# A change to a kernel

A Trainium2 kernel in raw Bass. Each change is traced through the code before it is run; then its result is given, and at the end why.

## The inputs

From the reference program:

~~~python
D_MODEL = 1024
BATCH = 1
SEQ = 256
DEPTH = 1
DEC_BATCH = 1
DEC_SEQ = 512
PAST_LEN = 128
D_REC = 512
N_REC_HEADS = 8
REC_HEAD = D_REC // N_REC_HEADS
CONV_W = 4
CONV_LEFT = 2
LRU_C = 8.0
D_SGU = 512
N_SGU_HEADS = 8
SGU_HEAD = D_SGU // N_SGU_HEADS
CHUNK = 128
D_MIX = D_REC + D_SGU
D_IN = 2 * D_REC + 2 * D_SGU
N_GROUPS = 4
N_EXP_PER_GROUP = 4
N_EXPERTS = N_GROUPS * N_EXP_PER_GROUP
TOP_K = 2
D_EXPERT = 512
D_PLE = 256
EPS = 1e-6
kernel_name = "hymba_style_rglru_sgu_hiermoe_encoder"
~~~

The reference program's inputs, by name, type and shape:

~~~text
x_prompt: float32 [1, 256, 1024]
x_sample: float32 [1, 512, 1024]
p_prompt: float32 [1, 1, 256, 256]
p_sample: float32 [1, 1, 512, 256]
g_mix: float32 [1, 1024]
w_in: float32 [1, 1024, 2048]
conv_w: float32 [1, 4, 512]
conv_b: float32 [1, 512]
lru_w_a: float32 [1, 2, 8, 64, 64]
lru_b_a: float32 [1, 2, 512]
lru_w_x: float32 [1, 2, 8, 64, 64]
lru_b_x: float32 [1, 2, 512]
lru_lambda: float32 [1, 2, 512]
sgu_ln_g: float32 [1, 512]
sgu_ln_b: float32 [1, 512]
sgu_w_s: float32 [1, 8, 128, 128]
sgu_b_s: float32 [1, 8, 128]
g_rec_out: float32 [1, 512]
g_sgu_out: float32 [1, 512]
w_out: float32 [1, 1024, 1024]
g_ffn: float32 [1, 1024]
w_router_group: float32 [1, 1024, 4]
b_router_group: float32 [1, 4]
w_router_expert: float32 [1, 1024, 16]
b_router_expert: float32 [1, 16]
w_exp_gate: float32 [1, 16, 1024, 512]
w_exp_up: float32 [1, 16, 1024, 512]
w_exp_down: float32 [1, 16, 512, 1024]
g_ple: float32 [1, 1024]
w_ple_gate: float32 [1, 1024, 1024]
w_ple_proj: float32 [1, 256, 1024]
g_final: float32 [1024]
~~~

## The kernel

This version passes the check below. Parts that the changes do not touch are left out, as marked.

~~~python
from contextlib import ExitStack
import concourse.bass as bass
from concourse import mybir
F32 = mybir.dt.float32
F32R = mybir.dt.float32r
BF16 = mybir.dt.bfloat16
I32 = mybir.dt.int32
ALU = mybir.AluOpType
ACT = mybir.ActivationFunctionType
AX = mybir.AxisListType
P = 128
D = 1024
KD = D // P
NPROMPT, NSAMPLE = 256, 512
NTOK = NPROMPT + NSAMPLE
NT = NTOK // P
SEGS = [(0, NPROMPT), (NPROMPT, NSAMPLE)]
DR = 512
C4 = DR // P
NH = 8
HD = DR // NH
NG, NEG = 4, 4
NE = NG * NEG
DE = 512
F4 = DE // P
DPLE = 256
EPS = 1e-6
CAP = 160
CAP2 = CAP - P
NO_ROWS = 4
FEW = 96
MAX_OVER = 2 * NTOK // CAP
NROUND = NE + MAX_OVER
NSLOT = NROUND * CAP
CLASSES = (128, 160)
NYG = 4
MASKED = -3.0e38
CONV_W, CONV_B, B_A, B_X, LAM, G_REC, G_SGU, B_S = 0, 16, 20, 28, 36, 44, 48, 52
NPAR = 60
def hybrid_encoder_kernel(nc, x_prompt, x_sample, p_prompt, p_sample, g_mix, w_in, conv_w, conv_b, lru_w_a,
# ... lines 41 to 44 left out
    n2_dram = nc.dram_tensor("n2_scratch", (NTOK, D), F32, kind="Internal").ap()
    y_dram = nc.dram_tensor("y_scratch", (NSLOT, D), F32, kind="Internal").ap()
    def token_rows(prompt, sample, i):
        src, at = (prompt, i) if i < 2 else (sample, i - 2)
        return src[at * P:(at + 1) * P, :]
    with ExitStack() as ctx:
        def sb(name, shape, dt=F32):
            return ctx.enter_context(nc.sbuf_tensor(name, shape, dt))
        def sem(name):
            return ctx.enter_context(nc.semaphore(name))
        big_at = [(nc.sbuf_usable_end - 4 * (6 * 4096 + 3 * NT * D + 5 * NTOK + C4 * NTOK + NH * P)) // 32 * 32]
        def region(name, shape):
            at = big_at[0]
            big_at[0] += 4 * shape[1] * (shape[2] if len(shape) > 2 else 1)
            return (nc.alloc_sbuf_tensor_at(name, shape, F32, offset=at),
                    nc.alloc_sbuf_tensor_at(name + "_r", shape, F32R, offset=at))
# ... lines 61 to 64 left out
        regR, regRR = region("regR", [P, 5 * NTOK])
        regX, regXR = region("regX", [P, C4 * NTOK])
        wsT, wsTR = region("wsT", [P, NH, P])
        def slot3(s):
            return ring[:, s, :].rearrange("p (k n) -> p k n", k=KD)
        early = ring[:, 5, :]
# ... lines 71 to 80 left out
        SPLIT = {"xr": (0, 1), "v": (2, 3), "u": (4, 0), "gr": (1, 2), "wo0": (3, 4), "wo1": (0, 1), "pg0": (1, 4), "pg1": (2, 5)}
        n3T_hi, n3T_lo = (regTR[:, 0:4 * D].rearrange("p (b a k t) -> p b a k t", b=2, a=2, k=KD)[:, :, a] for a in range(2))
        yg_buf = [regT[:, 4 * D:5 * D], regT[:, 5 * D:6 * D], regX[:, NT * DPLE:NT * DPLE + D],
                  wsT[:, :, :].rearrange("p h t -> p (h t)")]
        n2T_buf = regR[:, 0:2 * D].rearrange("p (b k t) -> p b k t", b=2, k=KD)
        ntok = regN[:, :].rearrange("p (i d) -> p i d", i=NT)
        v_tm = regN[:, 0:NT * DR].rearrange("p (i d) -> p i d", i=NT)
        u_tm = regN[:, NT * DR:2 * NT * DR].rearrange("p (i d) -> p i d", i=NT)
        gr = regN[:, 0:C4 * NTOK].rearrange("p (c t) -> p c t", c=C4)
        TR, TI, A0, TT, HF = (regR[:, j * NTOK:(j + 1) * NTOK] for j in range(5))
        xc = regX[:, :].rearrange("p (c t) -> p c t", c=C4)
        ident = sb("ident", [P, P])
        zeros = sb("zeros", [P, 512])
        ones = sb("ones", [P, 2])
        gB = sb("gB", [P, D])
        par_rows = regR[0:NPAR, 0:P]
        chan = sb("chan", [P, NPAR])
        wr = sb("wr", [P, KD, NG + NE])
        br = sb("br", [P, NG + NE])
        tri = sb("tri", [P, P], BF16)
        onesb = sb("onesb", [P, P], BF16)
# ... lines 102 to 123 left out
        def tiny(n):
            at = taken[0]
            taken[0] += n
            assert taken[0] <= 400
            return small[:, at:at + n]
# ... lines 129 to 158 left out
        def down_part(par, f, j):
            return ring[:, moe_slots(par)[2], f * D + j * 512:f * D + (j + 1) * 512]
        def down_low(par, f, j):
            return ringR[:, moe_slots(par)[2], f * D + j * 512:f * D + (j + 1) * 512]
        bank = [ctx.enter_context(nc.psum_tensor(f"bank{b}", [P, 512], F32)) for b in range(8)]
        x_in = [sem(f"x_in{i}") for i in range(NT)]
        ring_in = [sem(f"ring_in{s}") for s in range(6)]
        par_in = sem("par_in")
        wbd_in, ws_in, ln_in, wr_in, gB_in = sem("wbd_in"), sem("ws_in"), sem("ln_in"), sem("wr_in"), sem("gB_in")
        consts = sem("consts")
        filled = sem("filled")
        act_drained = sem("act_drained")
        dve_drained = sem("dve_drained")
        act_seq, dve_seq, pool_seq = sem("act_seq"), sem("dve_seq"), sem("pool_seq")
        sumsq_done, rstd_done, norm_done = sem("sumsq_done"), sem("rstd_done"), sem("norm_done")
        ln_var, ln_rstd, v_ready = sem("ln_var"), sem("ln_rstd"), sem("v_ready")
        zeroed = sem("zeroed")
        halves_ready, exp_lam, decay_ready = sem("halves_ready"), sem("exp_lam"), sem("decay_ready")
        rec_exp, rec_m2, rec_mult = sem("rec_exp"), sem("rec_m2"), sem("rec_mult")
        scan_part, rec_sum = sem("scan_part"), sem("rec_sum")
# ... lines 179 to 198 left out
        tlo_full, thi_full = sem("tlo_full"), sem("thi_full")
        ylo_drained, yhi_drained = sem("ylo_drained"), sem("yhi_drained")
        y_stored = [sem("y_stored0"), sem("y_stored1")]
        yg_in = [sem(f"yg_in{b}") for b in range(NYG)]
        p_in = sem("p_in")
        moe_added = sem("moe_added")
        gF_in, pgm_done = sem("gF_in"), sem("pgm_done")
        fin_sumsq, fin_rstd, fin_norm = sem("fin_sumsq"), sem("fin_rstd"), sem("fin_norm")
        stored = sem("stored")
        groups = [(f"nT{i}{j}", "dve") for i in range(NT) for j in range(2)]
        groups += [("par", "dve")]
        groups += [(f"xr{c}{s}", "dve") for c in range(C4) for s in range(2)]
        groups += [(f"wsT{j}", "act") for j in range(2)]
        fillers = [[f"v{2 * j + a}" for a in range(2)] for j in range(3)]
        fillers += [[f"u{2 * j + a}" for a in range(2)] for j in range(3)]
        gates_right = [f"gr{c}{s}" for c in range(C4) for s in range(2)]
        fillers += [[f"mix{hh}" for hh in range(NH)] + gates_right[:4], gates_right[4:]]
        for unit in range(8):
            groups += [(f"gate{unit}{g}{s}", "act") for g in range(2) for s in range(2)]
            groups += [(x, "dve" if x[:3] == "mix" else "act") for x in fillers[unit]]
        ys_order = [(c, s) for s in range(2) for c in range(C4)]
# ... lines 220 to 235 left out
        drain_count, seen = {}, {"act": 0, "dve": 0}
# ... lines 237 to 239 left out
        NGROUP = len(groups)
# ... lines 241 to 253 left out
        drainer = dict(allgroups)
        def ps(name):
            return bank[number[name] % 8]
        def wait_full(eng, name):
            eng.wait_ge(filled, number[name] + 1)
        def wait_drained(eng, name):
            eng.wait_ge(act_drained if drainer[name] == "act" else dve_drained, drain_count[name])
        def wait_bank(pe, name):
            n = number[name]
            if n >= 8 and not NGROUP <= n < NGROUP + 8:
                wait_drained(pe, allgroups[n - 8][0])
        class Chain:
            def __init__(self, eng, s):
                self.eng, self.sem, self.n = eng, s, 0
            def post(self, ins):
                self.n += 1
                ins.then_inc(self.sem, 1)
            def link(self, ins):
                self.post(ins)
                self.eng.wait_ge(self.sem, self.n)
        ssum, rstd = tiny(6 * 3), tiny(6 * 3)
# ... lines 275 to 278 left out
        nlam, lab, lexp, lden, ls, ls2, lpoly, sp = (tiny(8) for _ in range(8))
# ... lines 280 to 283 left out
        def tiny(n):
            at = taken[0] - first
            taken[0] += n
            assert at + n <= 5 * NTOK - 2900
            return regR[:, 2900 + at:2900 + at + n]
# ... lines 289 to 306 left out
        T_NUM, T_EXP, T_COUNT = 0, 1, 16
        def yg(n):
            return yg_buf[n % NYG]
        def added_at(step):
            return {-2: (0, 1), -1: ()}.get(step, (step + 2,) if step + 2 < NT else ())
        def moe_slots(par):
            return (1, 2, 3) if par == 0 else (4, 5, 0)
        QW = 1024
        def split_high(act, unit, loads=16):
            lo, hi = SPLIT[unit]
            act.wait_ge(ring_in[lo], loads)
            for q in range(4):
                c = slice(q * QW, (q + 1) * QW)
                nc.scalar.activation(ringR[:, hi, c], ring[:, lo, c], ACT.Copy).then_inc(hi_ready[unit], 1)
        def split_low(eng, engine, unit):
            lo, hi = SPLIT[unit]
            for q in range(4):
                c = slice(q * QW, (q + 1) * QW)
                eng.wait_ge(hi_ready[unit], q + 1)
                engine.tensor_tensor(ringR[:, lo, c], ring[:, lo, c], ringR[:, hi, c].bitcast(F32), ALU.subtract).then_inc(lo_ready[unit], 1)
        def both_parts(unit):
            return tuple(ringR[:, s, :].rearrange("p (k n) -> p k n", k=KD) for s in reversed(SPLIT[unit]))
        before = {0: 2, 1: 1, 2: 1, 3: 1, 4: 1, 5: 0}
        block = ctx.enter_context(nc.Block())
        @block.sync
        def _(sp):
            for i in range(NT):
                sp.dma_start(h[:, i, :], token_rows(x_prompt, x_sample, i)).then_inc(x_in[i], 16)
                if i == 0:
                    sp.dma_start(gB[:], g_mix[0].partition_broadcast(P)).then_inc(gB_in, 16)
            def load_in(s, col):
                sp.dma_start(slot3(s), w_in[:, col:col + DR].rearrange("(k p) n -> p k n", p=P)).then_inc(ring_in[s], 16)
            rows = lambda w, pat, **kw: w.rearrange(pat, **kw)
            for at_row, src in ((CONV_W, rows(conv_w, "k (c p) -> (k c) p", p=P)), (CONV_B, rows(conv_b, "o (c p) -> (o c) p", p=P)),
                                (B_A, rows(lru_b_a, "d (c p) -> (d c) p", p=P)), (B_X, rows(lru_b_x, "d (c p) -> (d c) p", p=P)),
                                (LAM, rows(lru_lambda, "d (c p) -> (d c) p", p=P)), (G_REC, rows(g_rec_out, "o (c p) -> (o c) p", p=P)),
                                (G_SGU, rows(g_sgu_out, "o (c p) -> (o c) p", p=P)), (B_S, sgu_b_s)):
                sp.dma_start(par_rows[at_row:at_row + src.shape[0], :], src).then_inc(par_in, 16)
            load_in(0, 0)
            sp.wait_ge(consts, 1)
            for g, src in enumerate((lru_w_a, lru_w_x)):
                for d in range(2):
                    for half in range(2):
                        lo = half * HD
                        dst = wbd[lo:lo + HD, (d * 2 + g) * C4 * P:(d * 2 + g + 1) * C4 * P].rearrange("i (c j) -> i c j", c=C4)[:, :, lo:lo + HD]
                        sp.dma_start(dst, src[d].rearrange("(c s) i j -> s i c j", s=2)[half]).then_inc(wbd_in, 16)
            sp.dma_start(w_s, sgu_w_s.rearrange("h t s -> t h s")).then_inc(ws_in, 16)
            load_in(2, 3 * DR)
            sp.dma_start(ln_g, sgu_ln_g[0].partition_broadcast(P)).then_inc(ln_in, 16)
            sp.dma_start(ln_b, sgu_ln_b[0].partition_broadcast(P)).then_inc(ln_in, 16)
            load_in(4, 2 * DR)
            sp.dma_start(wr[:, :, 0:NG], w_router_group.rearrange("(k p) n -> p k n", p=P)).then_inc(wr_in, 16)
            sp.dma_start(wr[:, :, NG:], w_router_expert.rearrange("(k p) n -> p k n", p=P)).then_inc(wr_in, 16)
            sp.dma_start(br[:, 0:NG], b_router_group[0].partition_broadcast(P)).then_inc(wr_in, 16)
            sp.dma_start(br[:, NG:], b_router_expert[0].partition_broadcast(P)).then_inc(wr_in, 16)
            wait_full(sp, f"xr{C4 - 1}1")
            load_in(1, DR)
            sp.wait_ge(consts, 16)
# ... lines 365 to 375 left out
            for i in range(NT):
                sp.dma_start(p_tm[:, i, :], token_rows(p_prompt, p_sample, i)).then_inc(p_in, 16)
            for j, (s, last) in enumerate(((3, "v5"), (0, "u5"))):
                wait_full(sp, last)
                sp.dma_start(slot3(s), w_out[:, j * 512:(j + 1) * 512].rearrange("(k p) n -> p k n", p=P)).then_inc(ring_in[s], 16)
            wait_full(sp, f"gr{C4 - 1}1")
            for i in range(NT):
                sp.dma_start(h[:, i, :], token_rows(x_prompt, x_sample, i)).then_inc(x_in[i], 16)
            def load_weights(s, src, e, waits):
                for sm, value in waits:
                    sp.wait_ge(sm, value)
                w = src[bass.ds(e, 1), :, :].rearrange("a r n -> (a r) n")
                dst = ring[:, s, :].rearrange("p (k n) -> p k n", k=F4) if src is w_exp_down else slot3(s)
                sp.dma_start(dst, w.rearrange("(k p) n -> p k n", p=P)).then_inc(ring_in[s], 16)
            def load_expert(par, e, waits):
                for s, src, wait in zip(moe_slots(par), (w_exp_gate, w_exp_up, w_exp_down), waits):
                    load_weights(s, src, e, wait)
# ... lines 393 to 415 left out
            for a, s in enumerate((1, 2)):
                sp.dma_start(slot3(s), w_ple_gate[:, a * 512:(a + 1) * 512].rearrange("(k p) n -> p k n", p=P)).then_inc(ring_in[s], 16)
            sp.wait_ge(yhi_full, NE - 1)
            sp.wait_ge(thi_full, NE - 1)
            sp.dma_start(ring[:, 3, 0:2 * D].rearrange("p (k n) -> p k n", k=2),
                         w_ple_proj.rearrange("(k p) n -> p k n", p=P)).then_inc(ring_in[3], 16)
            for i in range(NT):
                sp.wait_ge(fin_norm, i + 1)
# ... lines 424 to 454 left out
            def rstd_of(src, dst, n, scale, out_sem):
                ch.link(nc.gpsimd.tensor_scalar(src, src, scale, EPS, ALU.mult, ALU.add))
                nc.gpsimd.tensor_tensor(dst, src, nhalf[:, 0:n], ALU.pow).then_inc(out_sem, 1)
            def norm_rstd(k, tiles=range(NT)):
                for i in tiles:
                    pool.wait_ge(sumsq_done, k * NT + i + 1)
                    a = k * NT + i
                    rstd_of(ssum[:, a:a + 1], rstd[:, a:a + 1], 1, 1.0 / D, rstd_done)
# ... lines 463 to 478 left out
                def rows(n):
                    nc.gpsimd.indirect_dma_start(moe["xg", par][0:n, :], None, n2_dram,
                                                 bass.IndirectOffsetOnAxis(ap=ids[0:n, :], axis=0)).then_inc(gathered[par], 16)
                def further_rows(n):
                    nc.gpsimd.indirect_dma_start(moe["xg2", par][0:n, :], None, n2_dram,
                                                 bass.IndirectOffsetOnAxis(ap=ids2[0:n, :], axis=0)).then_inc(gathered[par], 16)
# ... lines 485 to 496 left out
            def count_of(r):
                return pool.value_load(table[0:1, bass.ds(r + T_COUNT, 1)], min_val=0, max_val=NTOK)
# ... lines 499 to 537 left out
        def _(pe):
            pe.wait_ge(consts, 16)
            def transposes(name, parts):
                wait_bank(pe, name)
                at = 0
                for src, n in parts:
                    q = nc.tensor.transpose(ps(name)[:src.shape[1], at:at + n], src, ident[0:n, 0:n])
                    at += n
                q.then_inc(filled, 1)
            def product(name, out, pairs):
                wait_bank(pe, name)
                for k, (a, b) in enumerate(pairs):
                    q = nc.tensor.matmul(out, a, b, start=(k == 0), stop=(k == len(pairs) - 1))
                q.then_inc(filled, 1)
            def product3(name, out, terms, quarters=None):
                wait_bank(pe, name)
                passes = [(a[i], b[j]) for a, b in terms for i, j in ((0, 0), (0, 1), (1, 0))]
                for n, (a, b) in enumerate(passes):
                    if quarters is not None and n % (len(passes) // 4) == 0:
                        pe.wait_ge(quarters, 4 * n // len(passes) + 1)
                    q = nc.tensor.matmul(out, a, b, start=(n == 0), stop=(n == len(passes) - 1))
                q.then_inc(filled, 1)
            def n_cols(k, i0, n):
                return nT_hi[:, k, i0:i0 + n, :], nT_lo[:, k, i0:i0 + n, :]
            def n_tile(k, i):
                return nT_hi[:, k, i, :], nT_lo[:, k, i, :]
            def norm_transposes(prefix, k, tiles=range(NT)):
                for i in tiles:
                    pe.wait_ge(norm_done, k * NT + i + 1)
                    for j in range(2):
                        transposes(f"{prefix}{i}{j}", [(ntok[:, i, (4 * j + a) * P:(4 * j + a + 1) * P], P) for a in range(4)])
            norm_transposes("nT", 0)
            pe.wait_ge(par_in, 16 * 8)
            transposes("par", [(par_rows[:, :], NPAR)])
            for i in range(NT):
                for j in range(2):
                    wait_drained(pe, f"nT{i}{j}")
            def channel_major(unit, c, s):
                t0, n = SEGS[s]
                name = f"{unit}{c}{s}"
                w = both_parts(unit)
                product3(name, ps(name)[:, 0:n], [([x[:, k, c * P:(c + 1) * P] for x in w], n_cols(k, t0 // P, n // P)) for k in range(KD)],
                         lo_ready["xr"] if name == "xr00" else None)
            for c in range(C4):
                for s in range(2):
                    channel_major("xr", c, s)
            pe.wait_ge(ws_in, 16)
            for j in range(2):
                transposes(f"wsT{j}", [(w_s[:, 4 * j + a, :], P) for a in range(4)])
            def filler(name):
                if name[0] in "vu":
                    i, w = int(name[1]), both_parts(name[0])
                    pe.wait_ge(lo_ready[name[0]], 4)
                    product3(name, ps(name)[:, :], [(n_tile(k, i), [x[:, k, :] for x in w]) for k in range(KD)])
                elif name[:3] == "mix":
# ... lines 593 to 601 left out
            for unit in range(8):
                c, d = unit // 2, unit % 2
                wait_drained(pe, f"xr{c}1")
                if unit == 0:
                    pe.wait_ge(wbd_in, 16 * 8)
# ... lines 607 to 613 left out
            for c, s in ys_order:
                tiles = ((0, 1, 2, 3), (4, 5))[s]
                if c == 0:
                    pe.wait_ge(us_scaled, tiles[-1] + 1)
                transposes(f"ysT{c}{s}", [(u_tm[:, i, c * P:(c + 1) * P], P) for i in tiles])
            def out_product(i, j, g):
                w = both_parts(f"wo{j}")
                src, row = ((xc_hi, xc_lo), 0) if g == "r" else ((ys_hi, ys_lo), C4)
                name = f"out{i}{j}{g}"
                product3(name, ps(name)[:, :], [([x[:, c, i * P:(i + 1) * P] for x in src], [x[:, row + c, :] for x in w]) for c in range(C4)])
# ... lines 624 to 667 left out
            def all_ids():
                pe.wait_ge(onehot_ready, 4)
                pairs = [(a, t) for a in range(2) for t in range(NT)]
                for out, part in ((bank[5][:, 0:2 * NE], slice(0, P)), (bank[5][0:CAP2, 2 * NE:4 * NE], slice(P, CAP))):
                    for n, (a, t) in enumerate(pairs):
                        q = nc.tensor.matmul(out, place_of[a][:, t, part], named[a][:, t, :, :].rearrange("p e u -> p (e u)"),
                                             start=(n == 0), stop=(n == len(pairs) - 1))
                q.then_inc(ids_full, 1)
            def over_ids(j):
                pe.wait_ge(onehot_ready, j + 5)
                for t in range(NT):
                    nc.tensor.matmul(bank[5][:, 0:2], onehot[:, t, 0:P], tokid[:, t, :], start=(t == 0), stop=(t == NT - 1))
                for t in range(NT):
                    q = nc.tensor.matmul(bank[5][0:CAP2, 2:4], onehot[:, t, P:CAP], tokid[:, t, :], start=(t == 0), stop=(t == NT - 1))
                q.then_inc(ids_full, 1)
            def turn(part, par, t_at):
                if not (isinstance(t_at, int) and t_at == 0 and part == 0):
                    pe.wait_ge(t_drained, 3 * t_at + part)
                    pe.sem_inc(turn_go, 1)
                for a in range(4 if part < 2 else KD):
                    if part < 2:
                        k = 4 * part + a
                        q = nc.tensor.transpose(bank[4][:, a * P:(a + 1) * P], moe["xg", par][:, k * P:(k + 1) * P], ident[:])
                    else:
                        q = nc.tensor.transpose(bank[4][:, a * CAP2:(a + 1) * CAP2], moe["xg2", par][:, a * P:(a + 1) * P], ident[0:CAP2, 0:CAP2])
                q.then_inc(t_full, 1)
            def hidden(f, par, n):
                sg, su, _ = moe_slots(par)
                half, col = f // 2, (f % 2) * 256
                for b, s in ((2 * half, sg), (2 * half + 1, su)):
                    for k in range(KD):
                        q = nc.tensor.matmul(bank[b][:, col:col + n], slot3(s)[:, k, f * P:(f + 1) * P], moe["xT", par][:, k, 0:n],
                                             start=(k == 0), stop=(k == KD - 1))
                return q
            def down(out, par, lo, n, j, chunks):
                for f in chunks:
                    high, low = down_hi[f][j], down_low(par, f, j)
                    x_high, x_low = hid_hi[:, f, lo:lo + n], hid_lo[:, f, lo:lo + n]
                    nc.tensor.matmul(out[0:n, :], x_high, high, start=(f == 0), stop=False)
                    nc.tensor.matmul(out[0:n, :], x_high, low, start=False, stop=False)
                    q = nc.tensor.matmul(out[0:n, :], x_low, high, start=False, stop=(f == F4 - 1))
                return q
            def by_size(count, body, sizes=CLASSES):
                if len(sizes) == 1:
                    body(sizes[0])
                    return
                low = sizes[:len(sizes) // 2]
                with pe.If(count < low[-1] + 1):
                    by_size(count, body, low)
                with pe.Else():
                    by_size(count, body, sizes[len(low):])
# ... lines 719 to 727 left out
                    def body(n, half=half):
                        hidden(2 * half, par, n)
                        hidden(2 * half + 1, par, n).then_inc(gu_full, 1)
# ... lines 731 to 762 left out
            def main_round(i, par, first):
                r = 2 * i + par
                loads = [16 * (before[s] + 1 + i) for s in moe_slots(par)]
                count = 32 * (i + 1) if par == 0 else 32 * (i + 2)
                one_round(r, par, loads, None if first else r - 1, (None, r + 1, count))
# ... lines 768 to 787 left out
            pe.wait_ge(gathered[1], 32 * (NE // 2))
            pe.wait_ge(ring_in[3], 16 * (1 + NE // 2 + more + 1))
            def embed(i):
                for j in range(2):
                    name = f"pp{i}{j}"
                    product(name, ps(name)[:, :], [(pT[:, k, i * P:(i + 1) * P], ring[:, 3, k * D + j * 512:k * D + (j + 1) * 512]) for k in range(2)])
# ... lines 794 to 809 left out
        def _(act):
            ch = Chain(act, act_seq)
            def sumsq(i, dst, ready, value, done=sumsq_done):
                act.wait_ge(ready, value)
                nc.scalar.activation(ntok[:, i, :], h[:, i, :], ACT.Square, accum_out=dst).then_inc(done, 1)
            def drain(name, out, func=ACT.Identity, view=None, **kw):
                wait_full(act, name)
                nc.scalar.activation(out, ps(name)[:, 0:out.free_size()] if view is None else view, func, **kw).then_inc(act_drained, 1)
            def high_nT(i):
                for j in range(2):
                    name = f"nT{i}{j}"
                    wait_full(act, name)
                    nc.scalar.activation(nT_hi[:, 4 * j:4 * j + 4, i, :], ps(name)[:, :].rearrange("p (k t) -> p k t", k=4),
                                         ACT.Copy).then_inc(nT_high, 1)
            for i in range(NT + 2):
                if i < NT:
                    sumsq(i, ssum[:, i:i + 1], x_in[i], 16)
                if i >= 2:
                    high_nT(i - 2)
            split_high(act, "xr")
            act.wait_ge(halves_ready, 1)
            nc.scalar.activation(lexp, lab, ACT.Exp, scale=-1.0).then_inc(exp_lam, 1)
            act.wait_ge(norm_done, NT)
            act.dma_start(gB[:], g_ffn[0].partition_broadcast(P)).then_inc(gB_in, 16)
            split_high(act, "v")
            for j in range(2):
                name = f"wsT{j}"
                drain(name, wsT[:, 4 * j:4 * j + 4, :], view=ps(name)[:, :].rearrange("p (h t) -> p h t", h=4))
            split_high(act, "u")
            def fill(name):
                if name[0] == "v":
                    drain(name, v_tm[:, int(name[1]), :], ACT.Gelu_apprx_tanh)
                elif name[0] == "u":
                    drain(name, u_tm[:, int(name[1]), :], ACT.Gelu_apprx_tanh)
                elif name[:2] == "gr":
                    t0, n = SEGS[int(name[3])]
                    wait_full(act, "mix7")
                    drain(name, gr[:, int(name[2]), t0:t0 + n], ACT.Gelu_apprx_tanh)
            for unit in range(8):
# ... lines 849 to 856 left out
                for g, dst in enumerate((TR, TI)):
                    for s, (t0, n) in enumerate(SEGS):
                        drain(f"gate{unit}{g}{s}", dst[:, t0:t0 + n], ACT.Tanh, scale=0.5, bias=hb[:, g * 8 + col:g * 8 + col + 1])
                act.wait_ge(act_drained, drain_count[f"gate{unit}01"])
                nc.scalar.activation(A0, TR, ACT.Exp, scale=c4[:, col:col + 1], bias=c4[:, col:col + 1]).then_inc(rec_exp, 1)
                nc.scalar.activation(TT, TR, ACT.Tanh, scale=c2[:, col:col + 1], bias=c2[:, col:col + 1]).then_inc(rec_exp, 1)
                def root():
                    act.wait_ge(rec_m2, unit + 1)
                    nc.scalar.activation(TR, TR, ACT.Sqrt, scale=0.25).then_inc(rec_mult, 1)
# ... lines 866 to 869 left out
                if unit == 6:
                    act.wait_ge(zeroed, 16 * 6)
                    for i in range(NT):
                        act.wait_ge(dve_drained, drain_count["mix7"])
                        nc.scalar.activation(zeros[:, :], u_tm[:, i, :], ACT.Square, accum_out=usum[:, i:i + 1]).then_inc(us_sq, 1)
                        act.wait_ge(us_sq, i + 1)
# ... lines 876 to 881 left out
            for c, s in ys_order:
# ... lines 883 to 885 left out
                nc.scalar.activation(ys_hi[:, c, t0:t0 + n], ps(name)[:, 0:n], ACT.Copy,
                                     scale=chan[:, G_SGU + c:G_SGU + c + 1]).then_inc(ys_high, 1)
            for c in range(C4):
                act.wait_ge(rec_y, c + 1)
                nc.scalar.activation(gr[:, c, :], xc[:, c, :], ACT.Square).then_inc(rec_sq, 1)
            for c in range(C4):
                nc.scalar.activation(xc_hi[:, c, :], xc[:, c, :], ACT.Copy, scale=chan[:, G_REC + c:G_REC + c + 1]).then_inc(rec_high, 1)
            split_high(act, "wo1", 32)
            wait_full(act, "ssq")
            for i in range(NT + 1):
# ... lines 896 to 900 left out
                if i >= 1:
# ... lines 902 to 904 left out
                    drain(name, n2T_buf[:, (i - 1) % 2, 4:8, :], view=ps(name)[:, :].rearrange("p (k t) -> p k t", k=4))
            act.dma_start(gB[:], g_ple[0].partition_broadcast(P)).then_inc(gB_in, 16)
            def turned(part, par, t_at):
                act.wait_ge(t_full, 3 * t_at + part + 1)
                if part < 2:
                    nc.scalar.activation(moe["xT", par][:, 4 * part:4 * part + 4, 0:P],
                                         bank[4][:, :].rearrange("p (k s) -> p k s", k=4), ACT.Copy).then_inc(t_drained, 1)
                else:
                    nc.scalar.activation(moe["xT", par][:, :, P:CAP],
                                         bank[4][:, 0:KD * CAP2].rearrange("p (k s) -> p k s", k=KD), ACT.Copy).then_inc(t_drained, 1)
            def silu_half(r, half, first):
                act.wait_ge(gu_full, 2 * r + half + 1)
                if not first:
                    act.wait_ge(hid_done, 2 * r - 1 + half)
                nc.scalar.activation(silu[:, 2 * half:2 * half + 2, :],
                                     bank[2 * half][:, :].rearrange("p (f s) -> p f s", f=2)[:, :, 0:CAP], ACT.Silu).then_inc(silu_done, 1)
            def hid_high_half(r, half):
                act.wait_ge(hid_raw, 2 * r + half + 1)
                nc.scalar.activation(hid_hi[:, 2 * half:2 * half + 2, :], hid[:, 2 * half:2 * half + 2, :], ACT.Copy).then_inc(hid_high, 1)
            def down_high(par, loads):
                act.wait_ge(ring_in[moe_slots(par)[2]], loads)
                for f in range(F4):
                    for j in range(2):
                        nc.scalar.activation(down_hi[f][j], down_part(par, f, j), ACT.Copy).then_inc(down_high_done, 1)
# ... lines 929 to 947 left out
            def main_round(i, par, first):
                r = 2 * i + par
                down_high(par, 16 * (before[moe_slots(par)[2]] + 1 + i))
                silu_half(r, 0, first)
                turned(0, 1 - par, r + 1)
                hid_high_half(r, 0)
                silu_half(r, 1, first)
                hid_high_half(r, 1)
                turned(1, 1 - par, r + 1)
                turned(2, 1 - par, r + 1)
                y_out(r, par, first, None if isinstance(i, int) else 32 * i)
# ... lines 959 to 980 left out
            def take_embed(i):
                for j in range(2):
                    drain(f"pp{i}{j}", pp_sb[2 * i + j])
# ... lines 984 to 991 left out
            act.wait_ge(y_stored[1], 32 * (NE // 2))
            act.dma_start(gF, g_final.partition_broadcast(P)).then_inc(gF_in, 16)
            for i in range(-2, NT + 1):
                if 0 <= i < NT:
# ... lines 996 to 1008 left out
                for j in range(2):
# ... lines 1010 to 1013 left out
                    wait_full(act, name)
                    nc.scalar.activation(sig[:, n % 2, :], ps(name)[:, :], ACT.Sigmoid).then_inc(act_drained, 1)
                sumsq(i - 1, fsum[:, i - 1:i], h_ready, 2 * i, fin_sumsq)
        @block.vector
        def _(dve):
            ch = Chain(dve, dve_seq)
            link, post = ch.link, ch.post
            V = nc.vector
            def drain(name, make):
                wait_full(dve, name)
                make(ps(name)).then_inc(dve_drained, 1)
            def normalise(k, i, gain_loads, src, scale):
                dve.wait_ge(rstd_done, k * NT + i + 1)
                dve.wait_ge(gB_in, 16 * gain_loads)
                V.scalar_tensor_tensor(out=ntok[:, i, :], in0=h[:, i, :], scalar=scale[:, src:src + 1], in1=gB[:],
                                       op0=ALU.mult, op1=ALU.mult).then_inc(norm_done, 1)
            def low_nT(i):
                for j in range(2):
                    dve.wait_ge(nT_high, 2 * i + j + 1)
                    drain(f"nT{i}{j}", lambda b: V.tensor_tensor(nT_lo[:, 4 * j:4 * j + 4, i, :], b[:, :].rearrange("p (k t) -> p k t", k=4),
                                                                 nT_hi[:, 4 * j:4 * j + 4, i, :].bitcast(F32), ALU.subtract))
            for i in range(NT):
                normalise(0, i, 1, i, rstd)
                if i >= 2:
                    low_nT(i - 2)
            low_nT(NT - 2)
            low_nT(NT - 1)
            split_low(dve, V, "xr")
            drain("par", lambda b: V.tensor_copy(chan[:, :], b[:, 0:NPAR]))
            dve.wait_ge(dve_drained, drain_count["par"])
            link(V.tensor_scalar(nlam, chan[:, LAM:LAM + 8], -1.0, None, ALU.mult))
            V.tensor_tensor(lab, chan[:, LAM:LAM + 8], nlam, ALU.max).then_inc(halves_ready, 1)
            link(V.tensor_scalar(hb, chan[:, B_A:B_A + 16], 0.5, None, ALU.mult))
            for c in range(C4):
                if c == 1:
                    dve.wait_ge(exp_lam, 1)
                    link(V.tensor_scalar(lden, lexp, 2.0, None, ALU.add))
                    link(V.reciprocal(lden, lden))
                    link(V.tensor_tensor(ls, lexp, lden, ALU.mult))
                    link(V.tensor_tensor(ls2, ls, ls, ALU.mult))
                    link(V.tensor_scalar(lpoly, ls2, 1.0 / 15, 1.0 / 13, ALU.mult, ALU.add))
                    for n in (11, 9, 7, 5, 3, 1):
                        link(V.tensor_tensor(lpoly, lpoly, ls2, ALU.mult))
                        link(V.tensor_scalar(lpoly, lpoly, 1.0 / n, None, ALU.add))
                    link(V.scalar_tensor_tensor(out=lpoly, in0=lpoly, scalar=2.0, in1=ls, op0=ALU.mult, op1=ALU.mult))
                    link(V.scalar_tensor_tensor(out=sp, in0=nlam, scalar=0.0, in1=lpoly, op0=ALU.max, op1=ALU.add))
                    link(V.tensor_scalar(c4, sp, -4.0, None, ALU.mult))
                    V.tensor_scalar(c2, sp, 2.0, None, ALU.mult).then_inc(decay_ready, 1)
                for s, (t0, n) in enumerate(SEGS):
                    name = f"xr{c}{s}"
                    wait_full(dve, name)
                    x = ps(name)
                    tap = lambda k: chan[:, CONV_W + k * C4 + c:CONV_W + k * C4 + c + 1]
                    o = xc[:, c, t0:t0 + n]
                    link(V.tensor_scalar(o, x[:, 0:n], tap(2), chan[:, CONV_B + c:CONV_B + c + 1], ALU.mult, ALU.add))
                    link(V.scalar_tensor_tensor(out=o[:, 1:n], in0=x[:, 0:n - 1], scalar=tap(1), in1=o[:, 1:n], op0=ALU.mult, op1=ALU.add))
                    link(V.scalar_tensor_tensor(out=o[:, 2:n], in0=x[:, 0:n - 2], scalar=tap(0), in1=o[:, 2:n], op0=ALU.mult, op1=ALU.add))
                    V.scalar_tensor_tensor(out=o[:, 0:n - 1], in0=x[:, 1:n], scalar=tap(3), in1=o[:, 0:n - 1],
                                           op0=ALU.mult, op1=ALU.add).then_inc(dve_drained, 1)
            def fill(name):
                if name[0] == "v":
                    i = int(name[1])
                    v = v_tm[:, i, :]
                    dve.wait_ge(act_drained, drain_count[name])
                    dve.wait_ge(ln_in, 32)
                    link(V.bn_stats(bn[:, 6 * i:6 * i + 6], v))
                    V.bn_aggr(mv[:, 2 * i:2 * i + 2], bn[:, 6 * i:6 * i + 6]).then_inc(ln_var, 1)
                    dve.wait_ge(ln_rstd, i + 1)
                    link(V.tensor_scalar(v, v, mv[:, 2 * i:2 * i + 1], lrstd[:, i:i + 1], ALU.subtract, ALU.mult))
                    link(V.tensor_tensor(v, v, ln_g, ALU.mult))
                    V.tensor_tensor(v, v, ln_b, ALU.add).then_inc(v_ready, 1)
                elif name[:3] == "mix":
                    hh = int(name[3])
                    if hh == 0:
                        dve.wait_ge(act_drained, drain_count["u5"])
                    uu = u_tm[:, :, hh * HD:(hh + 1) * HD]
                    drain(name, lambda b: V.scalar_tensor_tensor(out=uu, in0=b[:, 0:NT * HD].rearrange("p (i c) -> p i c", i=NT),
                                                                 scalar=chan[:, B_S + hh:B_S + hh + 1], in1=uu, op0=ALU.add, op1=ALU.mult))
            for unit in range(8):
                c, d = unit // 2, unit % 2
                dve.wait_ge(act_drained, drain_count[f"gate{unit}11"])
                link(V.scalar_tensor_tensor(out=TI, in0=TI, scalar=1.0, in1=xc[:, c, :], op0=ALU.add, op1=ALU.mult))
                dve.wait_ge(rec_exp, 2 * (unit + 1))
# ... lines 1097 to 1111 left out
                if d == 1:
                    V.tensor_tensor(xc[:, c, :], HF, TT, ALU.add).then_inc(rec_sum, 1)
                if unit == 6:
                    dve.wait_ge(us_rstd, 1)
# ... lines 1116 to 1122 left out
            for c in range(C4):
                dve.wait_ge(rec_sum, c + 1)
                dve.wait_ge(act_drained, drain_count[f"gr{c}1"])
                V.tensor_tensor(xc[:, c, :], xc[:, c, :], gr[:, c, :], ALU.mult).then_inc(rec_y, 1)
            for c in range(C4):
                dve.wait_ge(rec_high, c + 1)
                V.scalar_tensor_tensor(out=xc_lo[:, c, :], in0=xc[:, c, :], scalar=chan[:, G_REC + c:G_REC + c + 1],
                                       in1=xc_hi[:, c, :].bitcast(F32), op0=ALU.mult, op1=ALU.subtract).then_inc(rec_g, 1)
            def add_out(i, j, g):
                hs = h[:, i, j * 512:(j + 1) * 512]
                name = f"out{i}{j}{g}"
                if g == "r":
                    drain(name, lambda b: V.scalar_tensor_tensor(out=hs, in0=b[:, :], scalar=rrstd[:, i:i + 1], in1=hs, op0=ALU.mult, op1=ALU.add))
                else:
                    drain(name, lambda b: V.tensor_tensor(hs, b[:, :], hs, ALU.add))
                dve.wait_ge(dve_drained, drain_count[name])
            for n, (g, i) in enumerate(first_half):
                if g == "ssq":
# ... lines 1141 to 1143 left out
                if n < 4 or i >= 4:
                    dve.wait_ge(x_in[i], 32)
                add_out(i, 0, g)
                if n == 8:
                    split_low(dve, V, "wo1")
            dve.wait_ge(wr_in, 64)
            def take_n2T(i):
                drain(f"n2T{i}0", lambda b: V.tensor_copy(n2T_buf[:, i % 2, 0:4, :], b[:, :].rearrange("p (k t) -> p k t", k=4)))
            def take_logits(i):
                wait_full(dve, f"route{i}")
                post(V.tensor_tensor(glog[:, i, :], ps(f"route{i}")[:, 0:NG], br[:, 0:NG], ALU.add))
                drain(f"route{i}", lambda b: V.tensor_tensor(elog[:, i * NG:(i + 1) * NG, :].rearrange("p g e -> p (g e)"), b[:, NG:NG + NE],
                                                             br[:, NG:], ALU.add))
# ... lines 1157 to 1176 left out
            def first_max(x, mx, idx, onehot, cand, index, index_less, size):
                wide = lambda a: a.unsqueeze(2).to_broadcast(size)
                return [lambda: V.tensor_reduce(mx, x, AX.X, ALU.max),
                        lambda: V.tensor_tensor(cand, x, wide(mx), ALU.is_equal),
                        lambda: V.scalar_tensor_tensor(out=cand, in0=cand, scalar=-4.0, in1=index, op0=ALU.mult, op1=ALU.add),
                        lambda: V.tensor_reduce(idx, cand, AX.X, ALU.min),
                        lambda: V.tensor_tensor(onehot, index_less, wide(idx), ALU.is_equal)]
# ... lines 1184 to 1228 left out
            def make_onehot(j, e, ramp):
                dve.wait_ge(ids_full, j + 1)
                V.tensor_tensor(onehot, ramp.unsqueeze(1).to_broadcast([P, NT, CAP]),
                                rankm[:, bass.ds(e, 1), :].rearrange("p a i -> p (a i)").unsqueeze(2).to_broadcast([P, NT, CAP]),
                                ALU.is_equal).then_inc(onehot_ready, 1)
            def take_ids(j, gathered_before):
                dve.wait_ge(ids_full, j + 2)
                dve.wait_ge(gathered[0], gathered_before)
                V.tensor_reduce(overf[:, 0:1], bank[5][:, 0:2], AX.X, ALU.add).then_inc(ids_sum, 1)
                V.tensor_reduce(overf[0:CAP2, 1:2], bank[5][0:CAP2, 2:4], AX.X, ALU.add).then_inc(ids_sum, 1)
                dve.wait_ge(ids_sum, 2 * (j + 2))
                V.tensor_copy(overi[:, 0:1], overf[:, 0:1]).then_inc(ids_ready, 1)
                V.tensor_copy(overi[0:CAP2, 1:2], overf[0:CAP2, 1:2]).then_inc(ids_ready, 1)
# ... lines 1242 to 1290 left out
            def hid_half(r, half):
                dve.wait_ge(silu_done, 2 * r + half + 1)
                V.tensor_tensor(hid[:, 2 * half:2 * half + 2, :], silu[:, 2 * half:2 * half + 2, :],
                                bank[2 * half + 1][:, :].rearrange("p (f s) -> p f s", f=2)[:, :, 0:CAP], ALU.mult).then_inc(hid_raw, 1)
                dve.wait_ge(hid_high, 2 * r + half + 1)
                V.tensor_tensor(hid_lo[:, 2 * half:2 * half + 2, :], hid[:, 2 * half:2 * half + 2, :],
                                hid_hi[:, 2 * half:2 * half + 2, :].bitcast(F32), ALU.subtract).then_inc(hid_done, 1)
            def split_down(r, par):
                for f in range(F4):
                    for j in range(2):
                        dve.wait_ge(down_high_done, 8 * r + 2 * f + j + 1)
                        V.tensor_tensor(down_low(par, f, j), down_part(par, f, j), down_hi[f][j].bitcast(F32), ALU.subtract).then_inc(down_low_done, 1)
            def y_out(r, par, store_count):
                dve.wait_ge(ylo_full, r + 1)
                if store_count is not None:
                    dve.wait_ge(y_stored[par], store_count)
                V.tensor_copy(moe["y", par][:, 0:512], bank[6][:, :]).then_inc(ylo_drained, 1)
                dve.wait_ge(tlo_full, r + 1)
                V.tensor_copy(moe["y2", par][:, 0:512], bank[4][0:CAP2, :]).then_inc(ylo_drained, 1)
            dve.wait_ge(routed, 1)
            def main_round(i, par):
                r = 2 * i + par
                split_down(r, par)
                hid_half(r, 0)
                hid_half(r, 1)
                y_out(r, par, None if isinstance(i, int) else 32 * i)
# ... lines 1317 to 1334 left out
            def final_norm(i):
                dve.wait_ge(fin_rstd, i + 1)
                dve.wait_ge(gF_in, 16)
                V.scalar_tensor_tensor(out=ntok[:, i, :], in0=h[:, i, :], scalar=frstd[:, i:i + 1], in1=gF,
                                       op0=ALU.mult, op1=ALU.mult).then_inc(fin_norm, 1)
# ... lines 1340 to 1371 left out
_INS = ["x_prompt", "x_sample", "p_prompt", "p_sample", "g_mix", "w_in", "conv_w", "conv_b", "lru_w_a", "lru_b_a",
# ... lines 1373 to 1375 left out
_SQUEEZE = {"x_prompt": 1, "x_sample": 1, "p_prompt": 2, "p_sample": 2, "w_in": 1, "conv_w": 1, "lru_w_a": 1,
# ... lines 1377 to 1379 left out
def kernel(**inputs):
# ... lines 1381 to 1386 left out
    for name in _INS:
# ... lines 1388 to 1390 left out
        args.append(nc.dram_tensor(f"in_{name}", a.shape, _mybir.dt.from_np(a.dtype), kind="ExternalInput").ap())
    for name, n in (("y_prompt", NPROMPT), ("y_sample", NSAMPLE)):
        args.append(nc.dram_tensor(name, (n, D), F32, kind="ExternalOutput").ap())
# ... lines 1394 to 1397 left out
~~~

## The check

Each version is built for the chip and then run in the instruction-level simulator with its race detector on. The run must end, and the outputs must be finite and agree with the reference within bounds. A version can fail by a data race, a semaphore race, a deadlock, NaN or inf, wrong values, a read of memory that it has not written, or a refusal by the build. The simulator fills memory that was never written with NaN and refuses most reads of bytes that still belong to an earlier tile.

## Change 1, to the kernel above

~~~diff
--- before.py
+++ after.py
@@ -205,9 +205,12 @@
         gF_in, pgm_done = sem("gF_in"), sem("pgm_done")
         fin_sumsq, fin_rstd, fin_norm = sem("fin_sumsq"), sem("fin_rstd"), sem("fin_norm")
         stored = sem("stored")
-        groups = [(f"nT{i}{j}", "dve") for i in range(NT) for j in range(2)]
+        nT_of = lambda i: [(f"nT{i}{j}", "dve") for j in range(2)]
+        groups = nT_of(0) + nT_of(1)
+        for c in range(C4):
+            groups += [(f"xr{c}0", "dve")] + nT_of(2 + c)
         groups += [("par", "dve")]
-        groups += [(f"xr{c}{s}", "dve") for c in range(C4) for s in range(2)]
+        groups += [(f"xr{c}1", "dve") for c in range(C4)]
         groups += [(f"wsT{j}", "act") for j in range(2)]
         fillers = [[f"v{2 * j + a}" for a in range(2)] for j in range(3)]
         fillers += [[f"u{2 * j + a}" for a in range(2)] for j in range(3)]
@@ -330,19 +333,20 @@
         block = ctx.enter_context(nc.Block())
         @block.sync
         def _(sp):
+            def load_in(s, col):
+                sp.dma_start(slot3(s), w_in[:, col:col + DR].rearrange("(k p) n -> p k n", p=P)).then_inc(ring_in[s], 16)
             for i in range(NT):
                 sp.dma_start(h[:, i, :], token_rows(x_prompt, x_sample, i)).then_inc(x_in[i], 16)
                 if i == 0:
                     sp.dma_start(gB[:], g_mix[0].partition_broadcast(P)).then_inc(gB_in, 16)
-            def load_in(s, col):
-                sp.dma_start(slot3(s), w_in[:, col:col + DR].rearrange("(k p) n -> p k n", p=P)).then_inc(ring_in[s], 16)
+                if i == 1:
+                    load_in(0, 0)
             rows = lambda w, pat, **kw: w.rearrange(pat, **kw)
             for at_row, src in ((CONV_W, rows(conv_w, "k (c p) -> (k c) p", p=P)), (CONV_B, rows(conv_b, "o (c p) -> (o c) p", p=P)),
                                 (B_A, rows(lru_b_a, "d (c p) -> (d c) p", p=P)), (B_X, rows(lru_b_x, "d (c p) -> (d c) p", p=P)),
                                 (LAM, rows(lru_lambda, "d (c p) -> (d c) p", p=P)), (G_REC, rows(g_rec_out, "o (c p) -> (o c) p", p=P)),
                                 (G_SGU, rows(g_sgu_out, "o (c p) -> (o c) p", p=P)), (B_S, sgu_b_s)):
                 sp.dma_start(par_rows[at_row:at_row + src.shape[0], :], src).then_inc(par_in, 16)
-            load_in(0, 0)
             sp.wait_ge(consts, 1)
             for g, src in enumerate((lru_w_a, lru_w_x)):
                 for d in range(2):
@@ -566,21 +570,22 @@
                     pe.wait_ge(norm_done, k * NT + i + 1)
                     for j in range(2):
                         transposes(f"{prefix}{i}{j}", [(ntok[:, i, (4 * j + a) * P:(4 * j + a + 1) * P], P) for a in range(4)])
-            norm_transposes("nT", 0)
-            pe.wait_ge(par_in, 16 * 8)
-            transposes("par", [(par_rows[:, :], NPAR)])
-            for i in range(NT):
-                for j in range(2):
-                    wait_drained(pe, f"nT{i}{j}")
             def channel_major(unit, c, s):
                 t0, n = SEGS[s]
                 name = f"{unit}{c}{s}"
                 w = both_parts(unit)
                 product3(name, ps(name)[:, 0:n], [([x[:, k, c * P:(c + 1) * P] for x in w], n_cols(k, t0 // P, n // P)) for k in range(KD)],
                          lo_ready["xr"] if name == "xr00" else None)
+            norm_transposes("nT", 0, (0, 1))
+            wait_drained(pe, "nT11")
             for c in range(C4):
-                for s in range(2):
-                    channel_major("xr", c, s)
+                channel_major("xr", c, 0)
+                norm_transposes("nT", 0, (2 + c,))
+            pe.wait_ge(par_in, 16 * 8)
+            transposes("par", [(par_rows[:, :], NPAR)])
+            wait_drained(pe, f"nT{NT - 1}1")
+            for c in range(C4):
+                channel_major("xr", c, 1)
             pe.wait_ge(ws_in, 16)
             for j in range(2):
                 transposes(f"wsT{j}", [(w_s[:, 4 * j + a, :], P) for a in range(4)])
@@ -821,12 +826,16 @@
                     wait_full(act, name)
                     nc.scalar.activation(nT_hi[:, 4 * j:4 * j + 4, i, :], ps(name)[:, :].rearrange("p (k t) -> p k t", k=4),
                                          ACT.Copy).then_inc(nT_high, 1)
-            for i in range(NT + 2):
+            for i in range(2):
+                sumsq(i, ssum[:, i:i + 1], x_in[i], 16)
+            for i in range(2):
+                high_nT(i)
+            split_high(act, "xr")
+            for i in range(2, NT + 1):
                 if i < NT:
                     sumsq(i, ssum[:, i:i + 1], x_in[i], 16)
-                if i >= 2:
-                    high_nT(i - 2)
-            split_high(act, "xr")
+                if i >= 3:
+                    high_nT(i - 1)
             act.wait_ge(halves_ready, 1)
             nc.scalar.activation(lexp, lab, ACT.Exp, scale=-1.0).then_inc(exp_lam, 1)
             act.wait_ge(norm_done, NT)
@@ -1032,18 +1041,35 @@
                     dve.wait_ge(nT_high, 2 * i + j + 1)
                     drain(f"nT{i}{j}", lambda b: V.tensor_tensor(nT_lo[:, 4 * j:4 * j + 4, i, :], b[:, :].rearrange("p (k t) -> p k t", k=4),
                                                                  nT_hi[:, 4 * j:4 * j + 4, i, :].bitcast(F32), ALU.subtract))
-            for i in range(NT):
+            for i in range(2):
                 normalise(0, i, 1, i, rstd)
-                if i >= 2:
-                    low_nT(i - 2)
-            low_nT(NT - 2)
-            low_nT(NT - 1)
+            for i in range(2):
+                low_nT(i)
             split_low(dve, V, "xr")
+            def convolved(c, s):
+                t0, n = SEGS[s]
+                name = f"xr{c}{s}"
+                wait_full(dve, name)
+                x = ps(name)
+                tap = lambda k: chan[:, CONV_W + k * C4 + c:CONV_W + k * C4 + c + 1]
+                o = xc[:, c, t0:t0 + n]
+                link(V.tensor_scalar(o, x[:, 0:n], tap(2), chan[:, CONV_B + c:CONV_B + c + 1], ALU.mult, ALU.add))
+                link(V.scalar_tensor_tensor(out=o[:, 1:n], in0=x[:, 0:n - 1], scalar=tap(1), in1=o[:, 1:n], op0=ALU.mult, op1=ALU.add))
+                link(V.scalar_tensor_tensor(out=o[:, 2:n], in0=x[:, 0:n - 2], scalar=tap(0), in1=o[:, 2:n], op0=ALU.mult, op1=ALU.add))
+                V.scalar_tensor_tensor(out=o[:, 0:n - 1], in0=x[:, 1:n], scalar=tap(3), in1=o[:, 0:n - 1],
+                                       op0=ALU.mult, op1=ALU.add).then_inc(dve_drained, 1)
+            for i in range(2, NT + 1):
+                if i < NT:
+                    normalise(0, i, 1, i, rstd)
+                if i >= 3:
+                    low_nT(i - 1)
             drain("par", lambda b: V.tensor_copy(chan[:, :], b[:, 0:NPAR]))
             dve.wait_ge(dve_drained, drain_count["par"])
             link(V.tensor_scalar(nlam, chan[:, LAM:LAM + 8], -1.0, None, ALU.mult))
             V.tensor_tensor(lab, chan[:, LAM:LAM + 8], nlam, ALU.max).then_inc(halves_ready, 1)
             link(V.tensor_scalar(hb, chan[:, B_A:B_A + 16], 0.5, None, ALU.mult))
+            for c in range(C4):
+                convolved(c, 0)
             for c in range(C4):
                 if c == 1:
                     dve.wait_ge(exp_lam, 1)
@@ -1059,17 +1085,7 @@
                     link(V.scalar_tensor_tensor(out=sp, in0=nlam, scalar=0.0, in1=lpoly, op0=ALU.max, op1=ALU.add))
                     link(V.tensor_scalar(c4, sp, -4.0, None, ALU.mult))
                     V.tensor_scalar(c2, sp, 2.0, None, ALU.mult).then_inc(decay_ready, 1)
-                for s, (t0, n) in enumerate(SEGS):
-                    name = f"xr{c}{s}"
-                    wait_full(dve, name)
-                    x = ps(name)
-                    tap = lambda k: chan[:, CONV_W + k * C4 + c:CONV_W + k * C4 + c + 1]
-                    o = xc[:, c, t0:t0 + n]
-                    link(V.tensor_scalar(o, x[:, 0:n], tap(2), chan[:, CONV_B + c:CONV_B + c + 1], ALU.mult, ALU.add))
-                    link(V.scalar_tensor_tensor(out=o[:, 1:n], in0=x[:, 0:n - 1], scalar=tap(1), in1=o[:, 1:n], op0=ALU.mult, op1=ALU.add))
-                    link(V.scalar_tensor_tensor(out=o[:, 2:n], in0=x[:, 0:n - 2], scalar=tap(0), in1=o[:, 2:n], op0=ALU.mult, op1=ALU.add))
-                    V.scalar_tensor_tensor(out=o[:, 0:n - 1], in0=x[:, 1:n], scalar=tap(3), in1=o[:, 0:n - 1],
-                                           op0=ALU.mult, op1=ALU.add).then_inc(dve_drained, 1)
+                convolved(c, 1)
             def fill(name):
                 if name[0] == "v":
                     i = int(name[1])
~~~

### Trace

1. Hunks in order.
 - Group list: the `nT`, `xr` and `par` numbers change. With NT=6 and C4=4 it gives nT00 0, nT01 1, nT10 2, nT11 3, xr00 4, nT20 5, nT21 6, xr10 7, nT30 8, nT31 9, xr20 10, nT40 11, nT41 12, xr30 13, nT50 14, nT51 15, par 16, xr01 17, xr11 18, xr21 19, xr31 20. This touches banks (number % 8) and the values of `filled` and `drain_count`.
 - Sync: `load_in(0, 0)` moves to just after the load of x tile 1 (ring slot 0, `ring_in[0]`).
 - Tensor: transposes of tiles 0 and 1, `wait_drained(pe, "nT11")`, then xr{c}0 alternating with tile 2+c, then par, `wait_drained` on nT51, then xr{c}1.
 - Scalar: two sums of squares, two `high_nT`, `split_high(act, "xr")`, then tiles 2 to 5.
 - Vector, first part: two normalisations, two `low_nT`, `split_low`, `convolved` defined, tiles 2 to 5, then par, then four `convolved(c, 0)`.
 - Vector, second part: the inner convolution loop becomes `convolved(c, 1)`.

2. Sync hunk. Can the early load damage slot 0? It is still the first load of slot 0 and still posts 16 on `ring_in[0]`; `split_high` opens with `act.wait_ge(ring_in[lo], loads)`, lo=0, loads=16. No earlier printed line uses slot 0, and the load already stood before the `consts` wait. It closes.

3. Does the tensor engine fill in the numbered order, which `filled` assumes? Its issue order is nT00, nT01, nT10, nT11, xr00, nT20, nT21, xr10, nT30, nT31, xr20, nT40, nT41, xr30, nT50, nT51, par, xr01 to xr31. That equals the list, and the Trainium skill's TensorE page says matmuls start and complete in program order. So `wait_full` is sound for these names.

4. Start of the pipeline. Scalar posts `sumsq_done` 1 and 2; the Pool loop gives `rstd_done` 1 and 2; Vector normalises tiles 0 and 1; the tensor engine transposes groups 0 to 3. Scalar raises `nT_high` to 4 and Vector drains four groups, so `dve_drained`=4. Does xr00 start only on complete operands? `wait_drained(pe, "nT11")` needs 4, the fourth Vector group, and xr00's quarters wait on `lo_ready["xr"]`, posted by `split_low` after `hi_ready`. Scalar's split needs only the load. No cycle here.

5. Drain counts. The loop that fills `drain_count` is left out (lines 237 to 239). The printed `drain_count, seen = {}, {"act": 0, "dve": 0}` indicates a per-engine count over the list; both that reading and a count by real drain order are worked below. By list: nT11 4, xr00 5, nT20 6, nT21 7, xr10 8, nT30 9, nT31 10, xr20 11, nT40 12, nT41 13, xr30 14, nT50 15, nT51 16, par 17, xr01 18, xr31 21.

6. Does Vector drain in that order? After `split_low` the loop `for i in range(2, NT + 1)` runs: i=2 normalises tile 2; i=3 normalises tile 3 and calls `low_nT(2)`; i=4 normalises 4 and calls `low_nT(3)`; i=5 normalises 5 and calls `low_nT(4)`; i=6 calls `low_nT(5)`. Then par. Only afterwards come `convolved(0..3, 0)`. Real values: nT20 5, nT21 6, nT30 7, nT31 8, nT40 9, nT41 10, nT50 11, nT51 12, par 13, xr00 14, xr10 15, xr20 16, xr30 17, xr01 18. The list and the drains disagree from the fifth on; they meet again at 17.

7. Bank waits under list counts. nT30 (bank 0) needs 1, nT31 needs 2, xr20 needs 3, nT40 needs 4: all met. nT41 (number 12, bank 4) waits for group 4, xr00, value 5; nT20's drain raises the semaphore to 5. So the tensor engine proceeds and overwrites bank 4 while xr00 is unread. xr30 (bank 5) waits for 6, reached with nT20 and nT21 really drained. nT50 (bank 6) waits for 7, when nT21 is drained. nT51 (bank 7) waits for 8, xr10's listed value, met by nT31; xr10 is overwritten too. par (bank 0) waits for 9, after nT30's true 7. So xr00 and xr10 lose their data.

8. Is that overwrite a race that is met first? The only reader of xr00 is `convolved(0, 0)`, which must run after Vector's par section. The two writes of bank 4 are both on the tensor engine, in order. The overwrite shows only if Vector reaches that read, so the par section decides.

9. par section: `drain("par", ...)` raises `dve_drained` from 12 to 13. The next line is `dve.wait_ge(dve_drained, drain_count["par"])`, 17 under list counts. Every printed increment of `dve_drained` is on a Vector instruction in `drain` or `convolved`, and the four that would bring it to 17 are xr00 to xr30, issued after this wait on the same engine. Vector waits on itself for ever.

10. Could the left-out lines count by real drain order instead? Then xr00 would be 14 and par 13, and step 9's wait would pass. But nT41 would wait for `dve_drained` >= 14 for bank 4. Vector, before xr00, sits in `low_nT(4)`, whose second trip waits for `nT_high` 10; Scalar's `high_nT(4)` does `wait_full` on nT41, which the tensor engine has not issued. That is a cycle: nT41 needs xr00 drained, xr00's drain is after par and nT41 on Vector. So either count ends in a halt.

11. Remaining places. Scalar next waits on `halves_ready`, posted by Vector after the stuck wait, so it stops as well. The tensor engine stops at `wait_drained(pe, f"nT{NT - 1}1")`, value 16, with the semaphore at 13. Pool and sync depend on these for later stages; none of them is printed as raising `dve_drained`.

12. Operands of the moved instructions: `convolved` keeps the same accesses, one PSUM input per instruction, each linked to the next. `sumsq(2)` to `sumsq(5)` write ntok tiles that normalisation overwrites only after `rstd_done`, which follows `sumsq_done`. Nothing fails there earlier.

13. Weighing. The overwrite of xr00 in bank 4 is a real fault, but its reader is never reached under list counts. The halt holds on every schedule and under both readings of the counts: Vector at 13 waits for 17, or nT41 and xr00 wait on each other. The forecast is a deadlock, with Vector stuck right after draining par.

Verdict before the run: it deadlocks (chance of passing: 2 in 100).

### Result

The version deadlocked.

~~~text
DeadlockException: Deadlock detected!
simulate(): machine quiescent with 21 timeline(s) still parked — deadlock:
  core 0 I-101: parked on SemWait { wait: SyncWait { sync_type: semaphore, id: 119, ant_name: Some("filled"), wait_mode: sem_ge_imm, wait_value: Some(21), wait_reg: None }, receive_overhead_ns: 0 }
  core 0 I-1193: parked on SemWait { wait: SyncWait { sync_type: semaphore, id: 121, ant_name: Some("dve_drained"), wait_mode: sem_ge_imm, wait_value: Some(16), wait_reg: None }, receive_overhead_ns: 12 }
  core 0 I-300: parked on SemWait { wait: SyncWait { sync_type: semaphore, id: 150, ant_name: Some("hi_ready_v"), wait_mode: sem_ge_imm, wait_value: Some(1), wait_reg: None }, receive_overhead_ns: 35 }
[cut]
~~~

## Trying a fix

Steps 9 and 11 found this fault: I-1193 is likely the tensor engine's wait for `nT51` (16 on `dve_drained`), and I-101 is sync's `wait_full` on `xr31` (21 on `filled`). Vector must drain in list order, so `par`, whose `chan` the convolutions read, has to precede `xr00`.

~~~diff
--- before.py
+++ after.py
@@ -207,8 +207,7 @@
         stored = sem("stored")
         nT_of = lambda i: [(f"nT{i}{j}", "dve") for j in range(2)]
-        groups = nT_of(0) + nT_of(1)
+        groups = nT_of(0) + nT_of(1) + [("par", "dve")]
         for c in range(C4):
             groups += [(f"xr{c}0", "dve")] + nT_of(2 + c)
-        groups += [("par", "dve")]
         groups += [(f"xr{c}1", "dve") for c in range(C4)]
         groups += [(f"wsT{j}", "act") for j in range(2)]
@@ -578,10 +577,10 @@
                          lo_ready["xr"] if name == "xr00" else None)
             norm_transposes("nT", 0, (0, 1))
+            pe.wait_ge(par_in, 16 * 8)
+            transposes("par", [(par_rows[:, :], NPAR)])
             wait_drained(pe, "nT11")
             for c in range(C4):
                 channel_major("xr", c, 0)
                 norm_transposes("nT", 0, (2 + c,))
-            pe.wait_ge(par_in, 16 * 8)
-            transposes("par", [(par_rows[:, :], NPAR)])
             wait_drained(pe, f"nT{NT - 1}1")
             for c in range(C4):
@@ -1059,9 +1058,4 @@
                 V.scalar_tensor_tensor(out=o[:, 0:n - 1], in0=x[:, 1:n], scalar=tap(3), in1=o[:, 0:n - 1],
                                        op0=ALU.mult, op1=ALU.add).then_inc(dve_drained, 1)
-            for i in range(2, NT + 1):
-                if i < NT:
-                    normalise(0, i, 1, i, rstd)
-                if i >= 3:
-                    low_nT(i - 1)
             drain("par", lambda b: V.tensor_copy(chan[:, :], b[:, 0:NPAR]))
             dve.wait_ge(dve_drained, drain_count["par"])
@@ -1069,6 +1063,10 @@
             V.tensor_tensor(lab, chan[:, LAM:LAM + 8], nlam, ALU.max).then_inc(halves_ready, 1)
             link(V.tensor_scalar(hb, chan[:, B_A:B_A + 16], 0.5, None, ALU.mult))
-            for c in range(C4):
-                convolved(c, 0)
+            for i in range(2, NT + 1):
+                if i < NT:
+                    normalise(0, i, 1, i, rstd)
+                if i >= 3:
+                    convolved(i - 3, 0)
+                    low_nT(i - 1)
             for c in range(C4):
                 if c == 1:
~~~

List, fills and drains now share one order: `nT11` 4, `par` 5, `xr00` 6, `nT20` 7, up to `nT51` 17 and `xr31` 21. Group `nT41` in bank 5 waits for `xr00`, which Vector drains before `low_nT(2)`, so no cycle remains. Numbers from `xr01` on are unchanged. The remaining risk is a left-out line that places something in `regX` or `regR` during normalisation, or a race that the halt hid; both seem unlikely. Chance of passing: 88 in 100.

The patched version passed the check.

The pass confirms that the halt is gone, and no race or wrong value showed behind it; the patched version was not run on a chip. The patch cures the fault: each engine now drains in list order. It gives up the late `par`: the tensor engine waits for `par_in` before `xr00`. The try's "has to precede" is too strict, since `par` must come first only where the drain itself reads `chan`. Vector's drain could instead copy each `xr{c}0` to a free buffer, in list order, and convolve after `par`.

## Why change 1 failed

The rule comes from the code: `wait_drained` and the `drain_count` waits assume that each engine drains its groups in the order of `groups`. The original kernel was protected because it listed `par` before every xr group, and Vector drained the nT groups, then `par`, then the xr groups in that same order.

A chip would hang too: in the printed code no other engine raises `dve_drained`, and the Trainium skill's page on debugging hangs names unsatisfiable semaphore waits as a cause.

The trace in hindsight. Step 9 decided it. Vector's own parked line is cut from the message, so its wait for 17 is read from the code; the printed wait for 16, above the 13 that Vector reaches, agrees with it.

One slip is in step 6: "they meet again at 17" is false for names, since the 17th real drain would be xr30 and the listed 17th is par; after nT11 at 4 the next shared value is xr01 at 18.

Step 5 left open how the left-out loop counts. The message's 16 settles it: nT51 is 16 by list and would be 12 by drain order, and by drain order the tensor engine would have parked earlier, at nT41 on 14, so step 10's alternative falls away.

Step 7's second fault, xr00 and xr10 overwritten in banks 4 and 7 before any read, stands by the counts but was not run to its reader. The patched version lacks it: nT41 follows xr00 in bank 5 and nT51 follows xr10 in bank 0, and Vector now drains both xr groups at their listed counts, so the bank waits hold.

To carry over. When a change reorders a group list from which semaphore targets are counted, or the drains that the list describes, write each engine's real drain order beside the list and compare every target, including an engine's waits on its own semaphore.
